# A change to a kernel

A Trainium2 kernel in raw Bass. Each change is traced through the code before it is run; then its result is given, and at the end why.

## The inputs

From the reference program:

~~~python
D_MODEL = 1024
BATCH = 1
SEQ = 256
DEPTH = 1
CHUNK = 64
Q_BLOCK = 128
RMS_EPS = 1e-6
ROPE_THETA = 10000.0
MAX_STREAM_OFFSET_CHUNKS = 512
DA_HEADS = 8
DA_HEAD_DIM = 64
DA_QK_WIDTH = DA_HEADS * 2 * DA_HEAD_DIM
DA_V_DIM = 2 * DA_HEAD_DIM
DA_V_WIDTH = DA_HEADS * DA_V_DIM
MLA_HEADS = 8
MLA_Q_RANK = 384
MLA_KV_RANK = 256
MLA_NOPE_DIM = 128
MLA_ROPE_DIM = 64
MLA_V_DIM = 128
MLA_QK_DIM = MLA_NOPE_DIM + MLA_ROPE_DIM
MLA_V_WIDTH = MLA_HEADS * MLA_V_DIM
IN_SPLITS = (DA_QK_WIDTH, DA_QK_WIDTH, DA_V_WIDTH, MLA_Q_RANK, MLA_KV_RANK, MLA_ROPE_DIM,
             D_MODEL, D_MODEL)
IN_COLS = sum(IN_SPLITS)
D_FF = ((8 * D_MODEL // 3 + 255) // 256) * 256
RET_HEADS = 8
RET_QK_DIM = 64
RET_V_DIM = 128
DSA_HEADS = 8
DSA_HEAD_DIM = 64
DSA_KV_LATENT = 128
IDX_HEADS = 8
IDX_DIM = 64
IDX_TOPK = 256
N_BUCKETS = 32
MAX_DISTANCE = 128
N_GROUPS = 4
EXPERTS_PER_GROUP = 4
N_EXPERTS = N_GROUPS * EXPERTS_PER_GROUP
EXPERT_FF = 256
EXPERT_TOPK = 2
MOE_BLOCK = 4096
def setup_inputs(seed=0):
    out = dict(first_inputs(seed))
    for name, value in second_inputs(seed + 1).items():
        if name != "x":
            out[name + "_2"] = value
    return out
def setup_inputs(seed=0):
    import zlib
    import numpy as np
    out = dict(_drawn_inputs(seed))
    spreads = {}
    factors = {'q_a_norm': 6.802,
     'kv_a_norm': 4.676,
     'b_ada_2': 8.0,
     'norm_mix_g_2': 5.597,
     'ret_gn_g_2': 8.0,
     'dsa_kv_norm_g_2': 8.0,
     'rel_bias_2': 6.849,
     'b_gate_2': 8.0,
     'norm_ffn_g_2': 5.275,
     'b_group_router_2': 8.0,
     'b_expert_router_2': 8.0}
    for name, (base, spread) in spreads.items():
        noise = np.random.default_rng([zlib.crc32(name.encode()), seed]).standard_normal(out[name].shape)
        drawn = base * np.exp(spread * noise) if base else spread * noise
        out[name] = __import__('jax').numpy.asarray(drawn.astype(out[name].dtype))
    for name, factor in factors.items():
        out[name] = (out[name] * factor).astype(out[name].dtype)
    return out
~~~

## The kernel

This version passes the check below. Parts that the changes do not touch are left out, as marked.

~~~python
from contextlib import ExitStack
import numpy as np
import concourse.bass as bass
from concourse import mybir
F32 = mybir.dt.float32
F32R = mybir.dt.float32r
I32 = mybir.dt.int32
ALU = mybir.AluOpType
ACT = mybir.ActivationFunctionType
AX = mybir.AxisListType
P = 128
D = 1024
S = 256
NT = S // P
DK = D // P
CHUNK = 64
HEADS = 8
W = 512
# ... lines 19 to 29 left out
MLA_QK = NOPE + ROPE
# ... lines 31 to 35 left out
N_EXP = 16
# ... lines 37 to 48 left out
SM_DA, SM_CQ, SM_CKV, SM_LT, SM_B, SM_END = 0, 128, 512, 768, 896, 916
# ... lines 50 to 105 left out
def plan_blocks():
    order = [(f"in{n}", DK, "act") for n in (0, 1, 2, 3, 6, 7, 4, 5)]
    order += [(f"uq{n}", QR // P, "act") for n in range(3)]
    order += [(f"in{n}", DK, "act") for n in range(8, 12)]
    order += [(f"ukv{n}", KVR // P, "act") for n in range(4)]
# ... lines 111 to 117 stand in the diff
    blocks, number, unit, count = {}, 0, 0, {"act": 0, "dve": 0}
    names = []
# ... lines 120 to 132 left out
    order = [(f"x1.{g}", "dve") for g in range(4)]
# ... lines 134 to 174 left out
    for number, (name, engine) in enumerate(order):
# ... lines 176 to 179 left out
BLOCKS, BLOCK_NAMES, N_UNITS = plan_blocks()
# ... lines 181 to 247 left out
class Counted:
    def __init__(self, engine, done):
        self.engine, self.done, self.n = engine, done, 0
# ... lines 251 to 253 left out
    def mark(self, instruction):
        self.n += 1
        instruction.then_inc(self.done, 1)
    def wait(self):
        self.engine.wait_ge(self.done, self.n)
def two_blocks(nc, ins, consts, one_hot_d, small_d, lambda_d, router_d, rel_rows, out):
    ctx = ExitStack()
    with ctx:
        homes = {}
        def sb(name, shape, dt=F32):
            homes[name] = -(-nc.sbuf_base // 32) * 32
            return ctx.enter_context(nc.sbuf_tensor(name, shape, dt))
# ... lines 266 to 269 left out
        def sem(name):
            return ctx.enter_context(nc.semaphore(name))
        c_col = sb("c_col", [P, DK])
        ones = sb("ones", [P, 1])
# ... lines 274 to 288 left out
        rows = sb("rows", [P, 4, D])
        arena = sb("arena", [P, N_ARENA])
        probs = sb("probs", [P, 2, 2, SC_W])
        mix = sb("mix", [P, SC_W])
        probs_t = sb("probs_t", [P, 2, SC_W])
        idk_t = sb("idk_t", [P, 2 * S])
        act_junk = idk_t[:, :].bitcast(mybir.dt.bfloat16)
        tmp = sb("tmp", [P, 2, W])
        router_parts = sb("router_parts", [P, DK, 40], F32R)
        router_hi, router_lo = router_parts[:, :, 0:20], router_parts[:, :, 20:40]
        trig = sb("trig", [P, 4, NT, 32])
        router = sb("router", [P, DK, 20])
        cst = sb("cst", [P, C_END])
# ... lines 302 to 309 stand in the diff
        lin = psum("lin", [P, 4, W])
        turn = psum("turn", [P, 2, W])
        sco = psum("sco", [P, 2, W])
        ident = cst[:, C_ID:C_ID + P]
# ... lines 314 to 326 left out
        ob_hi, ob_lo = (arena_r[:, at1:at2].rearrange("p (h n) -> p h n", h=HEADS)[:, :, a * S:(a + 1) * S]
# ... lines 328 to 334 left out
        qr_t = [va[0][:, g * S:(g + 1) * S] for g in range(HEADS // 2)]
        gate1 = mod[:, 2 * D:6 * D].rearrange("p (t n) -> p t n", t=NT)
# ... lines 337 to 342 stand in the diff
        sel_mask = zz[:, 0, IQ:IQ + SC_W]
        rel_b = [zz[:, h // 4, h % 4 * S:(h % 4 + 1) * S] for h in range(HEADS)]
        early_slots = [rows[:, r, :] for r in (0, 2, 3)]
        ada_slots = [carve(5632 + n * D, D)[0] for n in range(4)]
        mod_hi = arena_r[:, 9728:9728 + 4 * D].rearrange("p (g n) -> p g n", g=4)
        n_small = len(SMALL)
        SP_W = n_small * P
        xn_lo, xn_hi = (arena_r[:, 2 * a * D:2 * (a + 1) * D].rearrange("p (t n) -> p t n", t=NT) for a in range(2))
        y_hi, y_lo = (arena_r[:, (2 + a) * D:(3 + a) * D] for a in range(2))
        xc_hi, xc_lo = (arena_r[:, 5632 + a * DK * SP_W:5632 + (a + 1) * DK * SP_W]
                        .rearrange("p (k n) -> p k n", k=DK) for a in range(2))
        first_hi = [arena_r[:, 8608:8608 + 2 * D].rearrange("p (s n) -> p s n", s=2),
                    arena_r[:, 5632:5632 + 2 * 1936].rearrange("p (s n) -> p s n", s=2)[:, :, 0:D]]
# ... lines 356 to 410 left out
        for name, width, eps, n, tokens in JOBS:
# ... lines 412 to 434 left out
        evac = {"act": sem("blocks_evacuated_by_act"), "dve": sem("blocks_evacuated_by_dve")}
# ... lines 436 to 439 left out
        x_in = [sem(f"x_rows{t}_landed") for t in range(NT)]
        rows_in = [sem(f"rows{r}_landed") for r in range(3)]
# ... lines 442 to 447 left out
        shift_summed = sem("shift_and_scale_summed")
# ... lines 449 to 454 stand in the diff
        tables_in = sem("tables_landed")
        ident_in = sem("identity_landed")
        gain_turned = sem("first_gains_turned")
        gain_ready = sem("first_gains_in_columns")
        one_hot_in = sem("bucket_choice_landed")
        rows_used = sem("gaproducts_used")
# ... lines 461 to 464 left out
        tanh_ready = sem("gates_tanh_ready")
# ... lines 466 to 582 left out
        def _(sp):
# ... lines 584 to 681 left out
            def load_experts():
# ... lines 683 to 697 left out
                for p in range(1, N_EXP):
                    if p + 1 == WORK.index(SMALL[0][0]):
                        sp.wait_ge(bases_ready, 2)
                    if p + 1 < N_EXP:
# ... lines 702 to 710 stand in the diff
            with sp.Fori(1, 2) as i:
                for j in range(2):
                    load("in0", i * (2 * W) + j * W, i * 8, BLOCKS["in0"][1] + 4 * j, True)
            def load_early(n):
                if n == 0:
                    sp.wait_ge(rows_used, 1)
# ... lines 717 to 721 left out
                sp.dma_start(early_slots[n % 3], ins["w_ada_2"][0, n % DK * P:(n % DK + 1) * P, c])\
# ... lines 723 to 729 left out
            sp.dma_start(rows[:, 1, :], row_source("ln_mix_post")).then_inc(rows_in[1], 16)
            load("wo0")
            sp.wait_ge(ada_done, 2 * DK)
            sp.dma_start(rows[:, 2, :], row_source("ln_ffn_pre")).then_inc(rows_in[2], 16)
            sp.dma_start(rows[:, 3, :], row_source("ln_ffn_post")).then_inc(rows_in[2], 16)
            load("wo1")
            load_mlp("FFN", N_FFN)
            with sp.Fori(0, 3) as i:
                for j in range(2):
# ... lines 739 to 747 stand in the diff
            sp.dma_start(rows[:, 0, :], row_source("norm_ffn_g_2")).then_inc(rows_in[0], 16)
# ... lines 749 to 755 stand in the diff
            load_gate_up(0, 0, (1,))
            load("xo0", parts=(2, 3))
# ... lines 758 to 779 left out
        def _(pool):
            step = Counted(pool, pool_step)
            step(pool.memset(st("neg_half"), -0.5))
            pool.memset(ones[:, :], 1.0).then_inc(mod_clear, 1)
# ... lines 784 to 786 left out
            def bias_row(c):
                pool.dma_start(mod[0:1, c], ins["b_ada_2"][:, c]).then_inc(bias_in, 16)
# ... lines 789 to 798 left out
            pool.dma_start(probs[:, 1, 0, 0:S], bass.AP(lambda_d.tensor, 0, [[0, P], [1, S]])).then_inc(consts_in, 16)
            pool.dma_start(small[:, :], bass.AP(small_d.tensor, 0, [[0, P], [1, SM_END]])).then_inc(consts_in, 16)
            pool.dma_start(rel_bias[:, :], ins["rel_bias_2"]).then_inc(consts_in, 16)
            pool.dma_start(probs_t[0:BUCKETS, 0, :], one_hot_d).then_inc(one_hot_in, 16)
            pool.dma_start(kv_up[:, :], ins["w_dsa_kv_up_2"][0]).then_inc(consts_in, 16)
# ... lines 804 to 806 left out
            def norm_job(name):
                number, at, width, eps, n, n_act, n_dve, tokens = jobs[name]
# ... lines 809 to 831 left out
            for n in range(4):
                pool.wait_ge(evac["act"], n + 1)
# ... lines 834 to 880 left out
            pool.wait_ge(rows_used, 3)
            pool.dma_start(rows[:, 0, :], row_source("norm_mix_g_2")).then_inc(pool_rows_in[0], 16)
            pool.dma_start(rows[:, 1, :], row_source("ret_gn_g_2")).then_inc(pool_rows_in[1], 16)
            with pool.Fori(0, 4) as i:
                for k in range(DK):
                    pool.wait_ge(ada_done, i * DK + (2 * DK + k - 3))
                    pool.dma_start(ada_slots[k % 4], ada_source(k, bass.ds(i * D + 2 * D, D)))\
# ... lines 888 to 892 left out
            for n in range(2):
                pool.wait_ge(evac["act"], BLOCKS["jn0"][4] + n)
                for t in range(NT):
                    rotate(pool, step, tmp, zz[:, t, n * W:(n + 1) * W].rearrange("p (g a n) -> p g a n", g=8, a=2),
                           cst[:, C_COS2 + 32 * t:C_COS2 + 32 * t + 32], cst[:, C_SIN2 + 32 * t:C_SIN2 + 32 * t + 32],
# ... lines 898 to 903 stand in the diff
                tiles = bass.AP(rel_rows.tensor, a * 4 * REL_W + P - 1,
# ... lines 905 to 934 left out
            def last_gained(t, c, added):
                pool.wait_ge(x_ready, 3 * NT + added)
                pool.tensor_tensor(xn[:, t, c], x[:, t, c], rows[:, 1, c], ALU.mult).then_inc(fin_gained, 1)
            pool.wait_ge(rows_in[1], 32)
# ... lines 939 to 944 left out
        def _(act):
# ... lines 946 to 976 left out
            def fill(n, until=None):
                end = unit_at[0] + n if until is None else BLOCKS[until][1] + BLOCKS[until][2]
                while unit_at[0] < end:
# ... lines 980 to 990 stand in the diff
                    split_to(unit_at[0] + LEAD + 1)
                    unit_at[0] += 1
                    ended += [name for name in BLOCK_NAMES if sum(BLOCKS[name][1:3]) == unit_at[0]]
                return ended
            def evacuate(name):
                number, u0, units, _, _ = BLOCKS[name]
                act.wait_ge(used, u0 + units)
                bank = 2 * (number % 2)
                kind = name.rstrip("0123456789")
                n = int(name[len(kind):])
                if name in ("jn6", "jn7"):
# ... lines 1002 to 1004 left out
                    i.then_inc(evac["act"], 1)
                    return
                if name in TURNED_HEADS:
                    for j in range(2):
                        h = 4 * n + 2 * j
                        if kind == "uq":
# ... lines 1011 to 1013 left out
                        i = act.activation(dst, lin[:, bank + j, :], ACT.Copy,
                                           scale=MLA_QK ** -0.5 if kind == "uq" else 1.0)
                    i.then_inc(evac["act"], 1)
                    return
                if name == "jn8":
                    for t in range(NT):
                        act.activation(zz[:, t, DKV:DKV + P], lin[:, bank + t, 0:P], ACT.Copy)
                        i = act.activation(zz[:, t, IN2_W - P:IN2_W], lin[:, bank + t, P:2 * P], ACT.Copy)
# ... lines 1022 to 1028 stand in the diff
                    elif kind == "in" and n < 6:
                        i = act.activation(qkv[:, t, n * W:(n + 1) * W], lin[:, bank + t, :], ACT.Copy,
                                           scale=rstd("x1", t))
                    elif kind == "in":
                        c, w = (n - 6) * W, IN1[n][1]
                        i = act.activation(lat[:, t, c:c + w], lin[:, bank + t, 0:w], ACT.Copy, scale=rstd("x1", t))
                    elif kind == "ukv":
                        i = act.activation(v1[t][:, (n - 2) * W:(n - 1) * W], lin[:, bank + t, :], ACT.Copy)
                    elif kind == "uq":
                        i = act.activation(q_rope[:, t, :], lin[:, bank + t, :], ACT.Copy)
                    else:
# ... lines 1040 to 1050 stand in the diff
                def pair(i, looped):
                    for j in range(2):
# ... lines 1053 to 1060 left out
                        bank = 2 * ((number + j) % 2)
# ... lines 1062 to 1064 left out
                        e.then_inc(evac["act"], 1)
# ... lines 1066 to 1135 left out
            for t in range(NT):
                act.wait_ge(x_in[t], 16)
# ... lines 1138 to 1155 left out
            act.wait_ge(evac["act"], BLOCKS["in7"][4])
# ... lines 1157 to 1168 left out
            def shift_copied(n0, n1):
                for n in range(n0, n1):
                    act.wait_ge(shift_summed, n + 1)
                    act.activation(mod[:, n * W:(n + 1) * W], sco[:, n % 2, :], ACT.Copy).then_inc(shift_out, 1)
# ... lines 1173 to 1200 left out
            scale = MLA_QK ** -0.5
# ... lines 1202 to 1264 left out
            wo_rooted(1)
            act.activation(st("route", 30, 1), st("neg_half", 0, 1), ACT.Silu)
# ... lines 1267 to 1277 stand in the diff
                    act.activation(act_s[:, t, :], lin[:, t, 0:EW], ACT.Silu, scale=scale(t)).then_inc(silud, 1)
            def mlp(name, label, n, scale=lambda t: 1.0):
# ... lines 1280 to 1282 left out
                for t in range(NT):
                    act.wait_ge(rstd_ready, jobs[f"x2.{t}"][0] + 1)
                    if t == 0:
                        act.wait_ge(ffn_first, 1)
                    else:
# ... lines 1288 to 1298 stand in the diff
                    act.wait_ge(turned, turn0 + e + 1 + shift_e)
                    act.activation(b_hi[:, 0:2, :], turn[:, 0, :].rearrange("p (k n) -> p k n", k=2), ACT.Copy)\
                        .then_inc(turn_hi, 1)
                    for j in range(1 if last else 6):
                        if j == 3:
                            silu_step(scale, u + 4, shift)
# ... lines 1305 to 1333 left out
            def u_rooted(label, t, number):
# ... lines 1335 to 1337 left out
                act.activation(rstd(label, t), ss(name, 1), ACT.Sqrt, scale=1.0 / D, bias=ss(name, 0)).then_inc(u_root, 1)
# ... lines 1339 to 1372 left out
            act.activation(mod[:, 10 * W:11 * W], sco[:, 0, :], ACT.Copy).then_inc(early_out, 1)
            block_loop("jn0", 3, zz)
            fill(0, "jn8")
            act.wait_ge(evac["act"], BLOCKS["jn8"][4])
# ... lines 1377 to 1385 left out
            turned_copy("lat", [(zz[:, :, DKV:DKV + 64], b[:, :, 0:64], 1.0),
                                (zz[:, :, DKV + 64:DKV + 128], b[:, :, 0:64], 1.0),
                                (probs_t[:, :, 0:64], zz[:, :, IK:IK + 64], 1.0),
                                (probs_t[:, :, 64:128], zz[:, :, IK:IK + 64], 1.0),
# ... lines 1390 to 1395 stand in the diff
            def gate_rows(t):
                if t:
                    act.wait_ge(gated_half, t)
                act.activation(tmp.rearrange("p a n -> p (a n)"), zz[:, t, RG:RG + D], ACT.Tanh, scale=0.5)\
                   .then_inc(tanh_ready, 1)
            for i in range(HEADS):
# ... lines 1402 to 1404 left out
                act.activation(probs[:, i % 2, 0, :], sco[:, i % 2, 0:SC_W], ACT.Relu).then_inc(relud, 1)
# ... lines 1406 to 1409 left out
            def ret_scale(n):
# ... lines 1411 to 1413 left out
                for t in range(NT):
                    i = act.activation(zz[:, t, RV + n * P:RV + (n + 1) * P], b[:, P * t:P * t + P], ACT.Identity,
                                       scale=rstd(f"ret{n}", t), bias=ss(f"ret{n}", 2 * t))
# ... lines 1417 to 1432 left out
            for i in range(HEADS + 2):
                if i < 2:
# ... lines 1435 to 1437 left out
                    else:
# ... lines 1439 to 1443 left out
                        turned_hi("re.3", a_hi, 6, 2)
# ... lines 1445 to 1452 stand in the diff
                    probs_out(f"dsp{i - 1}", i - 1, "dso")
# ... lines 1454 to 1538 left out
            act.activation(mix[0:40, 0:S], sco[0:40, 0, 0:S], ACT.Copy).then_inc(routed_out, 1)
# ... lines 1540 to 1550 left out
            def y_first_gated(t):
# ... lines 1552 to 1556 left out
                for n in range(2):
                    act.activation(y_first[t][:, n * W:(n + 1) * W], y_bank[t][n], ACT.Copy,
                                   scale=st("gates", N_EXP * t, 1)).then_inc(y_first_out, 1)
# ... lines 1560 to 1604 left out
            for t in range(NT):
# ... lines 1606 to 1609 left out
                act.activation(xn[:, t, 0:W], xn[:, t, 0:W], ACT.Copy, scale=rstd("fin", t)).then_inc(fin_scaled, 1)
        @block.vector
        def _(dve):
# ... lines 1613 to 1639 left out
            def fill(n, until=None):
                end = unit_at[0] + n if until is None else BLOCKS[until][1] + BLOCKS[until][2]
                while unit_at[0] < end:
                    split_to(unit_at[0] + LEAD + 1)
                    unit_at[0] += 1
                    for name in BLOCK_NAMES:
                        if BLOCKS[name][1] + BLOCKS[name][2] == unit_at[0] and BLOCKS[name][3] == "dve":
                            evacuate(name)
            def evacuate(name):
                number, u0, units, _, _ = BLOCKS[name]
                dve.wait_ge(used, u0 + units)
                bank = 2 * (number % 2)
                kind = name.rstrip("0123456789")
# ... lines 1653 to 1668 stand in the diff
                    i.then_inc(done, 1)
                elif kind in ("pb", "do"):
                    gate = gate1 if kind == "pb" else gate2
                    for t in range(NT):
                        merge_rows(name, gate, t)
                        if name == "pb0" and t == 0:
                            split_to(unit_at[0] + LEAD + 1)
                    dve.nop().then_inc(done, 1)
                elif kind == "wo":
                    pass
                else:
                    for t in range(NT):
                        gated_rows(n, t, done if t == NT - 1 else None)
# ... lines 1682 to 1687 left out
            def merge_last(name, gate, label, next_block, count):
# ... lines 1689 to 1698 left out
                dve.nop().then_inc(evac["dve"], 1)
                unit_at[0] = u_next
            def gated_rows(n, t, done):
                c = slice(n * W, (n + 1) * W)
                bank = 2 * (BLOCKS[f"xo{n}"][0] % 2)
# ... lines 1704 to 1709 left out
                else:
                    i.then_inc(done, 1)
# ... lines 1712 to 1737 left out
            def turned_lo(name, hi, lo, k0, nk):
# ... lines 1739 to 1742 left out
                dve.tensor_tensor(lo[:, k0:k0 + nk, :], src, up, ALU.subtract).then_inc(freed["dve"], 1)
# ... lines 1744 to 1761 left out
            def row_maxima(n, comps):
                dve.wait_ge(scored, n + 1)
                b = slice(0, 2) if comps == 2 else slice(n % 2, n % 2 + 1)
                late = sco[0:CHUNK, b, :].rearrange("p j (b c) -> p j b c", c=S)[:, :, :, CHUNK:P]
# ... lines 1766 to 1786 left out
            def mlp_added(t):
                dve.wait_ge(u_root, 2 * t + 1)
                step(dve.reciprocal(rstd("ffn", t), rstd("ffn", t)))
                for n, done in enumerate((x_half, x_ready)):
                    c = slice(n * W, (n + 1) * W)
                    dve.scalar_tensor_tensor(out=x[:, t, c], in0=xn[:, t, c], scalar=rstd("ffn", t), in1=x[:, t, c],
                                             op0=ALU.mult, op1=ALU.add).then_inc(done, 1)
            def u_modulated(t):
                dve.wait_ge(u_root, 2 * t + 2)
                step(dve.reciprocal(rstd("u", t), rstd("u", t)))
                for n, done in enumerate((u_half, xn_ready)):
                    c = slice(n * W, (n + 1) * W)
                    dve.scalar_tensor_tensor(out=xn[:, t, c], in0=xn[:, t, c], scalar=rstd("u", t), in1=mod[:, c],
                                             op0=ALU.mult, op1=ALU.add).then_inc(done, 1)
# ... lines 1801 to 1810 left out
            dve.wait_ge(gain_turned, 1)
            dve.tensor_copy(gain_col[:, :], sco[:, 0, 0:DK]).then_inc(gain_ready, 1)
            dve.wait_ge(gain_ready, 1)
            dve.nop().then_inc(rows_used, 1)
# ... lines 1815 to 1839 left out
            def start_step(k):
# ... lines 1841 to 1850 left out
                elif k == 5:
                    dve.wait_ge(route_hi, 1)
                    dve.tensor_tensor(router_lo, router[:, :, :], router_hi.bitcast(F32),
                                      ALU.subtract).then_inc(route_lo, 1)
# ... lines 1855 to 1956 left out
            dve.wait_ge(rows_in[1], 16)
            dve.wait_ge(rows_in[2], 32)
# ... lines 1959 to 1962 left out
            def wo_rows(t):
# ... lines 1964 to 1970 left out
                for n, done in enumerate((x2_half, xn_ready)):
                    c = slice(n * W, (n + 1) * W)
                    dve.tensor_tensor(xn[:, t, c], x[:, t, c], rows[:, 2, c], ALU.mult).then_inc(done, 1)
# ... lines 1974 to 1998 left out
            def mlp(name, n, e0, beside=None, late=None):
# ... lines 2000 to 2013 left out
                def one(e, u, last=False, shift=0, shift_e=0, beside=None, ahead=None):
                    dve.wait_ge(turn_hi, pairs0 + e + 1 + shift_e)
                    dve.tensor_tensor(b_lo[:, 0:2, :], turn[:, 0, :].rearrange("p (k n) -> p k n", k=2),
                                      b_hi[:, 0:2, :].bitcast(F32), ALU.subtract).then_inc(freed["dve"], 1)
# ... lines 2018 to 2049 left out
            def modulation_low(g0):
                for g in (g0 + 2, g0 + 3):
                    dve.wait_ge(mod_rounded, g - 1)
                    dve.tensor_tensor(mod_r[:, g, :], mod[:, g * D:(g + 1) * D], mod_hi[:, g - 2, :].bitcast(F32),
                                      ALU.subtract).then_inc(mod_split, 1)
# ... lines 2055 to 2075 left out
            dve.nop().then_inc(rows_used, 1)
# ... lines 2077 to 2086 left out
            def gate_rows(t):
                dve.wait_ge(tanh_ready, t + 1)
# ... lines 2089 to 2092 left out
                dve.nop().then_inc(gated_half, 1)
                step(dve.scalar_tensor_tensor(out=g, in0=g, scalar=0.5, in1=rows[:, 1, :], op0=ALU.mult,
# ... lines 2095 to 2100 stand in the diff
                for t in range(NT):
                    c = slice(0, P) if t == 0 else slice(P, SC_W)
# ... lines 2103 to 2187 left out
            for i in range(1, HEADS + 2):
# ... lines 2189 to 2191 left out
                    fill(DSA_FILL[i - 1])
                if i == HEADS:
# ... lines 2194 to 2201 stand in the diff
                    if h == HEADS - 1:
                        early_split(0)
# ... lines 2204 to 2206 left out
                    dve.tensor_tensor(b_lo[r, h // 2, :], bank_of(f"dso{h}")[r, 0:S],
                                      b_hi[r, h // 2, :].bitcast(F32), ALU.subtract).then_inc(freed["dve"], 1)
# ... lines 2209 to 2211 left out
            merge_rows("do0", gate2, 0)
# ... lines 2213 to 2217 left out
            dve.nop().then_inc(evac["dve"], 1)
# ... lines 2219 to 2221 left out
            dve.nop().then_inc(evac["dve"], 1)
            split_to(u_next + 4)
            dve.wait_ge(rows_in[0], 32)
# ... lines 2225 to 2243 left out
            dve.nop().then_inc(evac["dve"], 1)
# ... lines 2245 to 2272 left out
            dve.nop().then_inc(evac["dve"], 1)
# ... lines 2274 to 2282 left out
            def first_turn_lo(t):
# ... lines 2284 to 2286 left out
                dve.tensor_tensor(b_lo[:, 0:2, c], turn[:, 0, :].rearrange("p (k n) -> p k n", k=2)[:, :, c],
                                  b_hi[:, 0:2, c].bitcast(F32), ALU.subtract).then_inc(freed["dve"], 1)
# ... lines 2289 to 2300 left out
            bias = small[:, SM_B:SM_B + 20]
# ... lines 2302 to 2309 left out
            dve.tensor_tensor(per(route_x, 4), gl, over(top, 4), ALU.subtract).then_inc(route_in, 1)
# ... lines 2311 to 2330 left out
            dve.tensor_copy(member[:, 8:16], sco[:, 0, 0:8]).then_inc(dve_step, 1)
# ... lines 2332 to 2369 left out
            dve.tensor_tensor(route_y, v2, v1, ALU.subtract).then_inc(route_in, 1)
# ... lines 2371 to 2386 left out
            def expert_hidden(p):
                tokens = NT if dense(p) else 1
# ... lines 2389 to 2398 left out
            def expert_lo(p):
# ... lines 2400 to 2402 left out
                dve.tensor_tensor(b_lo[:, 0:2, 0:n], turn[:, 0, 0:2 * n].rearrange("p (k n) -> p k n", k=2),
                                  b_hi[:, 0:2, 0:n].bitcast(F32), ALU.subtract).then_inc(freed["dve"], 1)
            def side(p, step_name):
                for name in SIDE.get((p, step_name), ()):
                    if name.startswith("gather"):
                        k = int(name[6:])
                        dve.wait_ge(side_hi, k + 1)
                        dve.tensor_tensor(xc_lo[:, k, :], side_bank[name], xc_hi[:, k, :].bitcast(F32),
                                          ALU.subtract).then_inc(side_free, 1)
# ... lines 2412 to 2415 left out
            gate_in = per(st("gates"), N_EXP)
# ... lines 2417 to 2434 left out
            def slot_sums_lo(p):
                q = small_group(p)
                for n in range(2):
                    dve.wait_ge(slots_hi, 2 * q + n + 1)
                    dve.tensor_tensor(y_lo[:, n * W:(n + 1) * W], y_slots[n],
                                      y_hi[:, n * W:(n + 1) * W].bitcast(F32), ALU.subtract).then_inc(slots_lo, 1)
            def split_around(n, between):
                while split_at[0] < n:
                    u = split_at[0]
                    if (u - U_PAIRS) % 2 == 0:
                        dve.wait_ge(hi_ready, split_count(u + 1))
                        for v in range(2):
                            dve.tensor_tensor(lo_tiles(u, 2)[:, v, :], raw_tiles(u, 2)[:, v, :],
                                              hi_tiles(u, 2)[:, v, :].bitcast(F32), ALU.subtract).then_inc(lo_ready, 1)
# ... lines 2449 to 2456 left out
            for p in range(1, N_EXP - 1):
                u = gate_up_unit(p + 1) + AHEAD
                expert_lo(p)
                late = p + 2 < N_EXP and dense(p + 1) and not dense(p)
# ... lines 2461 to 2496 left out
            dve.wait_ge(rows_in[1], 32)
            for t in range(NT):
                if t == 1:
                    c = slice(W // 2, W)
                    dve.tensor_tensor(xn[:, 1, c], x[:, 1, c], rows[:, 1, c], ALU.mult).then_inc(fin_rest, 1)
# ... lines 2502 to 2508 left out
        def _(pe):
# ... lines 2510 to 2515 left out
            def bank_free(name):
                number = BLOCKS[name][0]
                if number >= 2:
                    before = BLOCKS[BLOCK_NAMES[number - 2]]
                    pe.wait_ge(evac[before[3]], before[4])
            def left(name):
                kind = name.rstrip("0123456789")
# ... lines 2523 to 2559 left out
            def product_unit(name, part, shift=0, first=None, tokens=(0, 1)):
# ... lines 2561 to 2575 left out
                wh = w_hi[:, u % NSLOT, :].rearrange("p (k n) -> p k n", k=UK)
                wl = w_lo[:, u % NSLOT, :].rearrange("p (k n) -> p k n", k=UK)
# ... lines 2578 to 2583 stand in the diff
                                  wh[:, k, 0:width], wl[:, k, 0:width], start, stop)
                if 1 in tokens:
# ... lines 2586 to 2592 left out
            def unit_high(name, part, t):
                bank, hi, lo, wh, wl, u, nk_all = unit_operands(name, part)
# ... lines 2595 to 2598 left out
            def unit_rest(name, part, t):
                bank, hi, lo, wh, wl, u, nk_all = unit_operands(name, part)
# ... lines 2601 to 2669 left out
            def block_loop(first, pairs, label, *rows_from):
                number, u0, units, engine, count = BLOCKS[first]
                for before in BLOCK_NAMES[max(0, number - 2):number]:
                    pe.wait_ge(evac[BLOCKS[before][3]], BLOCKS[before][4])
# ... lines 2674 to 2676 left out
                with pe.Fori(1, pairs) as i:
                    for j in range(2):
                        pe.wait_ge(evac[engine], i * 2 + (count - 2 + j))
# ... lines 2680 to 2702 left out
            def turn_block(label, t, source, ready, count):
                if label == "x1":
                    pe.wait_ge(x_in[t], 16)
# ... lines 2706 to 2729 left out
            def shift_sums(n0, n1):
                pe.wait_ge(ada_done, 2 * DK)
                for n in range(n0, n1):
                    if n >= 2:
                        pe.wait_ge(shift_out, n - 1)
                    pe.matmul(sco[:, n % 2, :], ones[:, :].broadcast_to([P, P]), mod[:, n * W:(n + 1) * W],
                              start=True, stop=True).then_inc(shift_summed, 1)
            def column_sums(bank, n):
                g, c = n // 2, slice(n % 2 * W, (n % 2 + 1) * W)
                pe.wait_ge(mod_split, g - 1)
                every = ones_r[:, :].broadcast_to([P, P])
                pe.matmul(bank, every, mod_hi[:, g - 2, c], start=True, stop=False)
                return pe.matmul(bank, every, mod_r[:, g, c], start=False, stop=True)
            def keep_clock(n):
# ... lines 2744 to 2756 stand in the diff
            pe.wait_ge(one_hot_in, 16)
            pe.wait_ge(consts_in, 96)
# ... lines 2759 to 2774 left out
            for i in range(HEADS + 2):
# ... lines 2776 to 2796 left out
                if i >= 2:
                    h = i - 2
                    pe.wait_ge(freed["act"], TURNS[f"dap{h}"][2])
                    if h == 0:
                        pe.wait_ge(evac["act"], BLOCKS["in5"][4])
# ... lines 2802 to 2821 left out
            pe.wait_ge(evac["act"], BLOCKS["ukv3"][4])
# ... lines 2823 to 2856 left out
            def mlp(name, label, n, rows_label):
# ... lines 2858 to 2871 left out
                def first_gate_up(u):
                    for t in range(NT):
                        dst = lin[:, t, :].rearrange("p (a n) -> p a n", a=2)
                        c = slice(t * P, (t + 1) * P)
                        for half in range(2):
# ... lines 2877 to 2889 left out
                                i = pe.matmul(dst, a_lo[:, kt, c], rh, start=False, stop=kt == DK - 1)
                            if t == 1:
# ... lines 2892 to 2900 stand in the diff
                    pe.wait_ge(hi_ready, u + 2)
                    for n_ in range(2):
# ... lines 2903 to 2925 left out
                def turn_hidden(e, shift_e=0):
                    pe.wait_ge(hid_ready, e + 1 + shift_e)
                    for k in range(2):
                        for t in range(NT):
                            at = k * S + t * P
                            i = pe.transpose(turn[:, 0, at:at + P], hid[:, t, k * P:(k + 1) * P], ident)
                    i.then_inc(turned, 1)
                def down(e, u, first=False, shift=0, shift_e=0):
                    pe.wait_ge(freed["dve"], freed0 + e + shift_e)
                    for k in range(2):
                        pe.wait_ge(lo_ready, u + k + 1 + shift)
                        s = (u + k) % NSLOT
                        for n_ in range(2):
                            wc = slice(n_ * W, (n_ + 1) * W)
                            for t in range(NT):
                                c = slice(t * P, (t + 1) * P)
                                i = three(y_bank[t][n_], b_hi[:, k, c], b_lo[:, k, c], w_hi[:, s, wc], w_lo[:, s, wc],
# ... lines 2943 to 2949 stand in the diff
                gate_up(u)
# ... lines 2951 to 2973 left out
            def banks_free(last):
                for engine in ("act", "dve"):
                    done = [BLOCKS[n][4] for n in BLOCK_NAMES if BLOCKS[n][3] == engine
                            and BLOCKS[n][1] <= BLOCKS[last][1]]
                    pe.wait_ge(evac[engine], max(done))
# ... lines 2979 to 2994 left out
            column_sums(sco[:, 0, :], 10).then_inc(early_summed, 1)
# ... lines 2996 to 3019 left out
            pe.wait_ge(evac["act"], BLOCKS["jn7"][4])
# ... lines 3021 to 3107 left out
            bank, hi, lo, wh, wl, u, nk_all = unit_operands("do0", 1)
# ... lines 3109 to 3323 left out
            def expert_turn(p):
# ... lines 3325 to 3327 left out
                tokens = NT if dense(p) else 1
# ... lines 3329 to 3409 left out
def kernel(**inputs):
# ... lines 3411 to 3425 left out
    for name, value in [(n, a[n]) for n in _WEIGHTS] + list(packed.items()):
        arrays[f"in_{name}_dram"] = value
        aps[name] = nc.dram_tensor(f"in_{name}_dram", value.shape, mybir.dt.from_np(value.dtype),
                                   kind="ExternalInput").ap()
# ... lines 3430 to 3435 left out
~~~

## The check

Each version is built for the chip and then run in the instruction-level simulator with its race detector on. The run must end, and the outputs must be finite and agree with the reference within bounds. A version can fail by a data race, a semaphore race, a deadlock, NaN or inf, wrong values, a read of memory that it has not written, or a refusal by the build. The simulator fills memory that was never written with NaN and refuses most reads of bytes that still belong to an earlier tile.

## Change 1, to the kernel above

~~~diff
--- before.py
+++ after.py
@@ -111,7 +111,7 @@
     order += [(f"{n}", DK, "dve") for n in ("pa0", "pa1", "pb0", "pb1", "wo0", "wo1")]
     order += [("FFN", 6 * N_FFN, None)]
     order += [(f"jn{n}", DK, "act") for n in (0, 1, 2, 3, 4, 5, 6, 8, 7)]
-    order += [(f"gt{n}", DK, "dve") for n in range(4)]
+    order += [(f"gt{n}", DK, "act") for n in range(4)]
     order += [("ro0", DK, "dve"), ("ro1", DK, "dve"), ("do0", DK // 2, "dve"), ("do1", DK // 2, "dve")]
     order += [("xo0", DK, "dve"), ("xo1", DK, "dve")]
     order += [("MOE", 6 * N_EXP, None)]
@@ -302,8 +302,11 @@
         small = sb("small", [P, SM_END])
         fold = sb("fold", [40, 20])
         ones_r = sb("ones_r", [P, 1], F32R)
+        minus_r = sb("minus_r", [P, 1], F32R)
         raw_r = rounded("raw", [P, NSLOT, UW])
         rows_r = rounded("rows", [P, 4, D])
+        bias_raw = rows[0:2, 2:4, :].rearrange("p a n -> p (a n)")
+        bias_parts = rows_r[:, 2:4, :].rearrange("p a n -> p (a n)")
         mod_r = rounded("mod", [P, 6, D])
         arena_r = rounded("arena", [P, N_ARENA])
         probs_r = rounded("probs", [P, 3, S])
@@ -337,6 +340,7 @@
         zz, bt1 = carve(0, NT, Z_W)
         rt_t, bt2 = carve(bt1, 4, 2 * S)
         gate2, bt3 = carve(bt2, NT, 2 * D)
+        bias_hi = arena_r[0:2, bt2:bt2 + 2 * D]
         idq_t = mod[:, 0:2 * D].rearrange("p (g n) -> p g n", g=8)
         assert max(at4, bt3) <= N_ARENA
         dv = zz[:, :, DQ:DQ + 2 * 64]
@@ -449,6 +453,10 @@
         shift_out = sem("shift_and_scale_copied")
         mod_rounded = sem("high_modulation_products_ready")
         mod_split = sem("low_modulation_products_ready")
+        gate_clear = sem("gates_bias_rows_cleared")
+        gate_in = sem("gates_bias_landed")
+        bias_high = sem("gates_bias_high_part_ready")
+        bias_split = sem("gates_bias_parts_ready")
         early_summed = sem("early_rows_summed")
         early_out = sem("early_rows_copied")
         gated_half = sem("retention_gates_begun")
@@ -702,9 +710,9 @@
                         load_gate_up(p + 1, expert(p + 1))
                     load_down(p, expert(p))
             sp.dma_start(cst[:, 0:P], consts[:, 0:P]).then_inc(ident_in, 16)
-            sp.dma_start(x[:, 0, :], ins["x"][0, 0:P, :]).then_inc(x_in[0], 16)
             sp.dma_start(rows[0:DK, 0, 0:P], ins["ln_mix_pre"].rearrange("a (k p) -> (a k) p", p=P))\
               .then_inc(rows_in[0], 16)
+            sp.dma_start(x[:, 0, :], ins["x"][0, 0:P, :]).then_inc(x_in[0], 16)
             load("in0")
             sp.dma_start(x[:, 1, :], ins["x"][0, P:S, :]).then_inc(x_in[1], 16)
             load("in1")
@@ -739,9 +747,6 @@
                     load("jn0", i * (2 * W) + j * W, i * 8, BLOCKS["jn0"][1] + 4 * j)
             for name in ("jn6", "jn8", "jn7"):
                 load(name)
-            sp.wait_ge(rows_used, 4)
-            gate_src = bass.AP(ins["b_gate_2"].tensor, 0, [[0, P], [1, 2 * D]])
-            sp.dma_start(rows[:, 2:4, :].rearrange("p a n -> p (a n)"), gate_src).then_inc(rows_in[2], 16)
             for n in range(4):
                 load(f"gt{n}")
             sp.wait_ge(rows_used, 5)
@@ -749,7 +754,7 @@
             sp.dma_start(rows[:, 1, :], row_source("norm_final_g_2")).then_inc(rows_in[1], 16)
             for name in ("ro0", "ro1", "do0", "do1"):
                 load(name)
-            sp.wait_ge(evac["dve"], BLOCKS["gt3"][4])
+            sp.wait_ge(evac["act"], BLOCKS["gt3"][4])
             load_gate_up(0, 0, (0,))
             load("xo0", parts=(0, 1))
             sp.wait_ge(scored, 3 * HEADS)
@@ -898,6 +903,10 @@
                            trig[:, 3, t, :], 8)
             pool.nop().then_inc(roped_qk, 1)
             norm_jobs("lt", "lt")
+            pool.wait_ge(rows_used, 4)
+            pool.memset(rows[:, 2:4, :].rearrange("p a n -> p (a n)"), 0.0).then_inc(gate_clear, 1)
+            pool.wait_ge(gate_clear, 1)
+            pool.dma_start(bias_raw, bass.AP(ins["b_gate_2"].tensor, 0, [[0, 2], [1, 2 * D]])).then_inc(gate_in, 16)
             pool.wait_ge(turned, TURNS["rt3"][0] + 1)
             pool.wait_ge(bv_copied, 32)
             for a in range(2):
@@ -980,11 +989,9 @@
                     split_to(unit_at[0] + LEAD + 1)
                     unit_at[0] += 1
                     for name in BLOCK_NAMES:
-                        if BLOCKS[name][1] + BLOCKS[name][2] == unit_at[0]:
-                            if BLOCKS[name][3] == "act":
-                                evacuate(name)
-                        if name in ("gt0", "gt1", "gt2") and sum(BLOCKS[name][1:3]) + 2 == unit_at[0]:
-                            gate_tanh(name)
+                        late = 1 if name[:2] == "gt" else 0
+                        if BLOCKS[name][1] + BLOCKS[name][2] + late == unit_at[0] and BLOCKS[name][3] == "act":
+                            evacuate(name)
             def split_ahead(n):
                 ended = []
                 for _ in range(n):
@@ -1022,7 +1029,9 @@
                     i.then_inc(evac["act"], 1)
                     return
                 for t in range(NT):
-                    if kind == "in" and n >= 8:
+                    if kind == "gt":
+                        i = act.activation(gate2[:, t, n * W:(n + 1) * W], lin[:, bank + t, :], ACT.Tanh, scale=0.5)
+                    elif kind == "in" and n >= 8:
                         c = (n - 8) * W
                         i = act.activation(gate1[:, t, c:c + W], lin[:, bank + t, :], ACT.Tanh,
                                            scale=st("half_r", t, 1))
@@ -1040,11 +1049,6 @@
                         w = LOADS[name][2]
                         i = act.activation(zz[:, t, n * W:n * W + w], lin[:, bank + t, 0:w], ACT.Copy)
                 i.then_inc(evac["act"], 1)
-            def gate_tanh(name):
-                n = int(name[2:])
-                act.wait_ge(evac["dve"], BLOCKS[name][4])
-                g = gate2[:, :, n * W:(n + 1) * W]
-                act.activation(g, g, ACT.Tanh, scale=0.5).then_inc(tanh_ready, 1)
             def block_loop(first, pairs, target, scale=lambda t: 1.0, start=None):
                 number, u0, units, _, _ = BLOCKS[first]
                 assert u0 + LEAD <= split_at[0] <= u0 + 4 and unit_at[0] == u0
@@ -1267,11 +1271,9 @@
             unit_at[0] = u_next
             act.wait_ge(x_ready, 1)
             squares("x2.0", [x[:, 0, :]])
-            shift_copied(0, 1)
             for g in (2, 3):
                 rows_hi_bank("x2", g)
-                if g == 2:
-                    shift_copied(1, 2)
+                shift_copied(g - 2, g - 1)
             def silu_step(scale, u_end, shift=0):
                 act.wait_ge(used, u_end + shift)
                 for t in range(NT):
@@ -1288,11 +1290,10 @@
                         act.wait_ge(used, u + 4)
                     act.activation(act_s[:, t, :], lin[:, t, 0:EW], ACT.Silu, scale=scale(t)).then_inc(silud, 1)
                     if t == 0:
-                        shift_copied(2, 3)
                         act.wait_ge(x_ready, NT)
                         squares("x2.1", [x[:, 1, :]])
                         split_to(u + 6)
-                shift_copied(3, 4)
+                shift_copied(2, 4)
                 split_to(u + 4 + LEAD)
                 u += 4
                 def one(e, u, last=False, shift=0, shift_e=0, behind_first=None):
@@ -1390,6 +1391,9 @@
                                 (dv[:, :, 0:64], b[:, :, 64:128], 1.0),
                                 (dv[:, :, 64:128], b[:, :, 64:128], 1.0)])
             turned_copy("rt3", [(rt_t[:, 3, :], bank_of("rt3"), 1.0)])
+            act.wait_ge(gate_in, 16)
+            act.activation(minus_r[:, :], ones[:, :], ACT.Copy, scale=-1.0)
+            act.activation(bias_hi, bias_raw, ACT.Copy).then_inc(bias_high, 1)
             fill(0, "jn7")
             turned_copy("dt4", [(idk_t[:, :], bank_of("dt4"), 1.0)])
             fill(1)
@@ -1445,8 +1449,6 @@
                         fill(DSA_FILL[1])
                     continue
                 fill(DSA_FILL[i])
-                if i == 4:
-                    gate_tanh("gt3")
                 if i < HEADS:
                     exps(2 * HEADS + i, 1)
                 if i <= HEADS:
@@ -1653,16 +1655,10 @@
                 n = int(name[len(kind):])
                 c = slice(n * W, (n + 1) * W)
                 done = evac["dve"]
-                if kind == "gt":
-                    dve.wait_ge(rows_in[2], 48)
-                    bias = rows[:, 2 + n // 2, (n % 2) * W:(n % 2) * W + W]
-                    for t in range(NT):
-                        i = dve.tensor_tensor(gate2[:, t, c], lin[:, bank + t, :], bias, ALU.add)
-                    i.then_inc(done, 1)
-                elif kind in ("pa", "ro"):
+                if kind in ("pa", "ro"):
                     gate = gate1 if kind == "pa" else gate2
                     if kind == "ro":
-                        dve.wait_ge(tanh_ready, NT + 4)
+                        dve.wait_ge(evac["act"], BLOCKS["gt3"][4])
                     for t in range(NT):
                         i = dve.scalar_tensor_tensor(out=gate[:, t, c], in0=gate[:, t, c], scalar=1.0,
                                                      in1=lin[:, bank + t, :], op0=ALU.add, op1=ALU.mult)
@@ -2095,6 +2091,9 @@
                                               op1=ALU.mult))
                 if t == 1:
                     dve.nop().then_inc(rows_used, 1)
+            dve.wait_ge(bias_high, 1)
+            dve.scalar_tensor_tensor(out=bias_parts[0:2, :], in0=bias_hi.bitcast(F32), scalar=ident[0:2, 1:2],
+                                     in1=bias_raw, op0=ALU.mult, op1=ALU.subtract).then_inc(bias_split, 1)
             fill(1)
             for i in range(HEADS):
                 dve.wait_ge(relud, i + 1)
@@ -2194,8 +2193,6 @@
                     fill(DSA_FILL[i])
                 if 2 <= i < HEADS:
                     rows_normalised(2 * HEADS + i)
-                if i == 3:
-                    evacuate("gt3")
                 if i >= 2:
                     h = i - 2
                     r = slice(64 * (h % 2), 64 * (h % 2) + 64)
@@ -2578,6 +2575,12 @@
                 for k in range(min(UK, nk_all - part * UK)):
                     kt = part * UK + k
                     start, stop = kt == 0, kt == nk_all - 1
+                    if start and name[:2] == "gt":
+                        pe.wait_ge(bias_split, 1)
+                        n, start = int(name[2:]), False
+                        for t in tokens:
+                            pe.matmul(lin[:, 2 * (number % 2) + t, :], minus_r[:, :].broadcast_to([P, P]),
+                                      bias_parts[:, n * W:(n + 1) * W], start=True, stop=False)
                     for t in tokens:
                         c = slice(t * P, (t + 1) * P)
                         i = three(lin[:, 2 * (number % 2) + t, 0:width], hi[:, k0 + kt, c], lo[:, k0 + kt, c],
@@ -2744,13 +2747,13 @@
                 for _ in range(n):
                     pe.matmul(sco[:, 1, 0:P], ident, ident, start=True, stop=True)
             pe.wait_ge(ident_in, 16)
+            pe.wait_ge(rows_in[0], 16)
+            pe.transpose(sco[:, 0, 0:DK], rows[0:DK, 0, 0:P], ident[0:DK, 0:DK]).then_inc(gain_turned, 1)
             keep_clock(4)
             pe.wait_ge(x_in[0], 16)
             turn_all("x1.0", [col(x[:, 0, :], k) for k in range(4)])
-            pe.wait_ge(rows_in[0], 16)
-            pe.transpose(sco[:, 0, 0:DK], rows[0:DK, 0, 0:P], ident[0:DK, 0:DK]).then_inc(gain_turned, 1)
             turn_all("x1.1", [col(x[:, 0, :], k) for k in range(4, 8)])
-            keep_clock(8)
+            keep_clock(6)
             block_loop("in0", 2, "x1", 0, x)
             fill(0, "in4")
             fill(2)
@@ -2892,9 +2895,9 @@
                                 i.then_inc(used, 2)
                         if t == 0:
                             i.then_inc(ffn_first, 1)
-                            shift_sums(0, 2)
+                            shift_sums(0, 1)
                             turn_x2(2)
-                            shift_sums(2, 3)
+                            shift_sums(1, 2)
                             turn_x2(3)
                 def last_down(e, u):
                     pe.wait_ge(turn_hi, HI_MADE[f"{label}{e}"])
@@ -2943,7 +2946,7 @@
                                           first and k == 0, False)
                         i.then_inc(used, 1)
                 first_gate_up(u)
-                shift_sums(3, 4)
+                shift_sums(2, 4)
                 assert turn_at[0] == turn0
                 u += 4
                 turn_hidden(0)
~~~

### Trace

**1. Hunks in order.**
- a. `plan_blocks`: `gt0..3` move from "dve" to "act"; later counts of `evac["act"]` rise, those of `evac["dve"]` fall.
- b. New `minus_r` [P,1] F32R; views `bias_raw` (`rows[0:2, 2:4]`, F32) and `bias_parts` (`rows_r[:, 2:4]`, F32R).
- c. `bias_hi` = `arena_r[0:2, bt2:bt2+2048]`, the start of `gate2`.
- d. Semaphores `gate_clear`, `gate_in`, `bias_high`, `bias_split`.
- e. SP: the `ln_mix_pre` load goes ahead of `x[:, 0]`.
- f. SP: the `rows_used >= 4` wait and the broadcast bias load go (third `rows_in[2]` increment).
- g. SP: the expert load waits on `evac["act"]` for `gt3`.
- h. Pool: memset of `rows[:, 2:4]`, then the bias DMA into two partitions.
- i. ACT `fill`: `gt` blocks evacuated one unit late; `gate_tanh` calls go.
- j. ACT `evacuate`: Tanh from `lin` into `gate2`. `gate_tanh` removed.
- k. ACT: `shift_copied` calls moved (two hunks).
- l. ACT: writes `minus_r` and `bias_hi`.
- m. ACT: `gate_tanh("gt3")` removed.
- n. DVE: `gt` branch removed; `ro` waits on `evac["act"]`.
- o. DVE: one `scalar_tensor_tensor` writes `bias_parts[0:2]`.
- p. DVE: `evacuate("gt3")` removed.
- q. PE: bias matmul opens each `gt` group.
- r. PE: gain transpose ahead of `keep_clock(4)`; `keep_clock(6)`.
- s. PE: `shift_sums` calls moved (two hunks).

**2. Bias arithmetic (l, o, q).** `ident[0:2, 1:2]` is 0 on partition 0 and 1 on partition 1. With `op0=mult, op1=subtract`, partition 0 gets 0·hi − b = −b and partition 1 gets hi − b. The output is F32R. Taking that write to round as ACT's write of `bias_hi` does, partition 0 holds −hi and partition 1 holds −lo. The matmul with `minus_r` = −1 on 128 partitions sums to hi + lo; partitions 2..127 hold the memset's zeros. The old result tanh(0.5·(lin + b)) is reproduced by `ACT.Tanh, scale=0.5` on the seeded bank. If the write does not round, the sum is off by rounding only.

**3. Accumulation flags (q).** For `kt == 0` each token t gets `start=True` into bank `2*(number%2)+t`, a full [128, 512] bank, and `start` is then False for `three`. The Trainium skill, "PSUM — Partial Sum Buffer", states that `first_mm` clears only the bank holding the output, and that matmuls complete in program order. The two tokens use different banks, so neither clears the other's bits. The `bank_free` call ahead of `product_unit` lies in lines left out. Whether any `gt` unit goes through `unit_high` is also not printed.

**4. Order on `rows[:, 2:4]` (h, l, o, q).** Are earlier readers done before the memset? `pool.wait_ge(rows_used, 4)` is the same guard the removed SP load had on the same bytes. The chain then runs memset → `gate_clear` 1 → DMA → `gate_in` 16 → ACT copy → `bias_high` 1 → DVE in-place write → `bias_split` 1 → PE. ACT's read of `bias_raw` ends before DVE overwrites it, by `bias_high`. The DVE operation overlaps input and output exactly, with all inputs starting at partition 0. `gate_in` and `gate_clear` each have one incrementer. The remaining wait on `rows_in[2]` is 32, met by the two `ln_ffn` loads; the wait for 48 left with its increment.

**5. `minus_r` (l).** It is written on ACT just before the `bias_hi` copy and carries no increment. The same PSUM page calls the ScalarE queue strict FIFO, and the increment sits on the following engine instruction; PE reads it after `bias_high` and `bias_split`. `ones` was set by Pool at the start, and PE's `shift_sums` read it long before ACT's `shift_copied` waits, so ACT sits behind that.

**6. `bias_hi` inside `gate2` (c, j).** ACT writes arena columns bt2..bt2+2048 on partitions 0–1, DVE reads them, and ACT later overwrites them with `gate2[:, 0, ...]`. That overwrite waits on `used`, raised by PE units issued after `pe.wait_ge(bias_split, 1)`, so the read is over. An earlier tenant is the open question: `ada_slots` (5632..9728) and `mod_hi` (9728..13824) share the arena and `bt2` is not printed. Their readers serve the FFN phase and the early column sums, and ACT has by then waited on `early_summed` work and on turns through `rt3`; the lines for the remaining column sums are left out.

**7. Who writes those bytes under the name PE reads (b, h, q)?** The matmul's moving operand `bias_parts[:, n*W:(n+1)*W]` is F32R over 128 partitions. Partitions 0–1 are written as F32R by DVE. Partitions 2..127 are written only by `pool.memset(rows[:, 2:4, :]...)`, under the F32 name `rows`. `rounded("rows", ...)` names the same tensor, and its definition is left out, so the printed lines show an alias of zeroed bytes. Zero is the same value in both types. Whether the build demands an F32R producer for every such byte, the Trainium skill does not say; this stays the largest risk and is not shown to fail.

**8. Deadlock around `gt` (a, h, i, l).** ACT waits for `gate_in` after `turned_copy("rt3")` and before `fill(0, "jn7")`. Pool issues the DMA after `norm_jobs("lt", "lt")` and before its own wait on `rt3`, needing nothing ACT does later; the latent norm feeds the `lat` turn ahead of `rt3`. DVE waits on `bias_high` before `fill(1)`; PE needs `bias_split` only at `gt0`, after `jn7`. Late evacuation: `gt0` ends at unit u+U and is evacuated at u+U+1, while PE needs it for `gt2` at u+2U. `gt2` is needed for `ro0`, `gt3` for `ro1`, each a block later. `gt3` depends on ACT's `unit_at` stepping one past its end inside `fill`; `DSA_FILL` is left out. `bank_free` takes engine and count from `BLOCKS`, so they follow the plan. The evacuation order jn7, gt0..gt3 matches the count order.

**9. `tanh_ready` (j, m, n).** Four increments go along with the `NT + 4` wait. `gate_rows` still increments twice, and DVE waits for t+1. DVE's `ro` read of `gate2` now stands behind ACT's `gt3` count.

**10. Shift sums (k, s).** PE order: n=0, `turn_x2(2)`, n=1, `turn_x2(3)`, token 1, n=2, n=3. ACT order: `rows_hi_bank` 2, copy 0, `rows_hi_bank` 3, copy 1, Silu t=0, Silu t=1, copies 2 and 3. Copy 0 waits for `shift_summed` 1, issued before turn 2. n=2 reuses `sco[:, 0]` after `shift_out >= 1`, n=3 reuses `sco[:, 1]` after 2; both copies precede the Silus. PE writes bank 1 while ACT reads bank 0. No cycle forms.

**11. Start (e, r).** The gain transpose writes `sco[:, 0]`, `keep_clock` writes `sco[:, 1]`, so DVE's copy of bank 0 meets no PE write there. Both loads keep separate semaphores.

**12. Weighing.** No printed line gives a certain fault. The riskiest new access is the F32R matmul read of `bias_parts` over memset partitions, ordered by `pe.wait_ge(bias_split, 1)` at the end of the `gate_clear`, `gate_in`, `bias_high` chain. A refusal over that operand is possible, then a race on `bias_hi`. The forecast is a pass.

Verdict before the run: it passes the check (chance of passing: 57 in 100).

### Result

The version read memory that it had not written, or went out of bounds.

~~~text
RuntimeError: Attempt to read data for sbuf tensor rows_r_50 (id: 39) accessed memory that's potentially conflicting with
  - rows (line 265, 
~~~

## Trying a fix

Step 7 names it: `pe.matmul` reads `bias_parts` (`rows_r_50`, id 39) over 128 partitions, but 2 to 127 were last written as `rows`, allocated at line 265. The cut message shows no more. One full-height DVE write supplies every F32R byte, using operations already present.

~~~diff
--- before.py
+++ after.py
@@ -306,5 +306,5 @@
         raw_r = rounded("raw", [P, NSLOT, UW])
         rows_r = rounded("rows", [P, 4, D])
-        bias_raw = rows[0:2, 2:4, :].rearrange("p a n -> p (a n)")
+        bias_raw = rows[:, 2:4, :].rearrange("p a n -> p (a n)")
         bias_parts = rows_r[:, 2:4, :].rearrange("p a n -> p (a n)")
         mod_r = rounded("mod", [P, 6, D])
@@ -341,5 +341,5 @@
         rt_t, bt2 = carve(bt1, 4, 2 * S)
         gate2, bt3 = carve(bt2, NT, 2 * D)
-        bias_hi = arena_r[0:2, bt2:bt2 + 2 * D]
+        bias_hi = arena_r[:, bt2:bt2 + 2 * D]
         idq_t = mod[:, 0:2 * D].rearrange("p (g n) -> p g n", g=8)
         assert max(at4, bt3) <= N_ARENA
@@ -907,5 +907,5 @@
             pool.memset(rows[:, 2:4, :].rearrange("p a n -> p (a n)"), 0.0).then_inc(gate_clear, 1)
             pool.wait_ge(gate_clear, 1)
-            pool.dma_start(bias_raw, bass.AP(ins["b_gate_2"].tensor, 0, [[0, 2], [1, 2 * D]])).then_inc(gate_in, 16)
+            pool.dma_start(bias_raw[0:2, :], bass.AP(ins["b_gate_2"].tensor, 0, [[0, 2], [1, 2 * D]])).then_inc(gate_in, 16)
             pool.wait_ge(turned, TURNS["rt3"][0] + 1)
             pool.wait_ge(bv_copied, 32)
@@ -2093,5 +2093,5 @@
                     dve.nop().then_inc(rows_used, 1)
             dve.wait_ge(bias_high, 1)
-            dve.scalar_tensor_tensor(out=bias_parts[0:2, :], in0=bias_hi.bitcast(F32), scalar=ident[0:2, 1:2],
+            dve.scalar_tensor_tensor(out=bias_parts, in0=bias_hi.bitcast(F32), scalar=ident[:, 1:2],
                                      in1=bias_raw, op0=ALU.mult, op1=ALU.subtract).then_inc(bias_split, 1)
             fill(1)
~~~

ACT now copies the zeros too, and DVE computes 0·0 − 0 on partitions 2 to 127, so all bytes that `pe.matmul` reads belong to `rows_r`. Partitions 0 and 1 and every semaphore count stay. New risk: `bias_hi` covers `gate2` columns on 128 partitions, where an earlier arena tenant may still be read. A later fault in the reordered `gt` work could also have been hidden. A pass is likelier than not. Chance of passing: 70 in 100.

The patched version passed the check.

The run confirms that `bias_parts` is accepted once DVE writes it whole, and raises no race on the widened `bias_hi`. It tested no hunk alone and was not on a chip. The patch quiets the check rather than changing the result: partitions 2..127 hold ordered zeros before and after. It gives up no overlap and no part of the change; no further place shows in the printed code. The value of `bt2` and the lines of the earlier arena readers are left out, so the widening of `bias_hi` rests on this run and not on the printed code.

## Why change 1 failed

The rule comes from the check and the message: most reads of bytes last written as another tensor are refused, this matmul's among them, even where the two overlap by design. Before the change, DMA filled the gate bias and DVE read it, both under `rows`.

By the code, likely only the checker objects: the zeros are ordered before the matmul. Not run on a chip.

The trace in hindsight. Step 7 found the place, but asserted that "`rounded("rows", ...)` names the same tensor", which the message refutes, and weighed only a build refusal. It never applied the check's stated rule on bytes belonging to an earlier tile.

The printed code pointed the other way. `sb` records each address in `homes[name]`, which suggests second tensors laid over the first. In the passing kernel `column_sums` reads `mod_r[:, g, c]` only after DVE writes `mod_r[:, g, :]` on all partitions under that name. The change broke that pattern.

Step 12 named the right access as the riskiest, but feared only the build refusal there, and its forecast of a pass was wrong: the build accepted the operand, and the refusal came in the run. Its second fear was a race on `bias_hi`. The layout behind it, `bias_hi` over `gate2`, stands in the patched version, widened to 128 partitions, and the detector raised nothing there. The arithmetic of step 2 and the ordering chain of step 4 hold.

To carry over. When a change reads bytes that two overlaid tensors share (such as `rows` and its F32R alias `rows_r`), check that every partition and column of the read was last written through the tensor that the read uses. For most reads, a matmul's operands among them, a memset under the other name does not satisfy the simulator, even when it is ordered and writes zeros.
